# A change to a kernel

A Trainium2 kernel in raw Bass. Each change is traced through the code before it is run; then its result is given, and at the end why.

## The inputs

From the reference program:

~~~python
D_MODEL = 1024
BATCH = 1
SEQ = 256
DEPTH = 2
N_MIXERS = 2
N_MLA_LAYERS = (DEPTH + 1) // 2
N_SB_LAYERS = DEPTH // 2
BLOCK_Q = 128
EPS = 1e-6
MLA_HEADS = 8
MLA_Q_LORA = 384
MLA_KV_LORA = 256
MLA_NOPE = 128
MLA_ROPE = 64
MLA_V = 128
ROPE_THETA = 10000.0
POS_OFFSET_MAX = 4096
SB_HEADS = 8
SB_HEAD_DIM = D_MODEL // SB_HEADS
MEM_LEN = 256
MEM_HEADS = 4
MEM_HEAD_DIM = 128
D_FF = 4 * D_MODEL
NEG_BIG = -1e30
N_A_LAYERS = DEPTH // 2
N_B_LAYERS = DEPTH - N_A_LAYERS
ALPHA = (2.0 * DEPTH) ** 0.25
BETA = (8.0 * DEPTH) ** -0.25
LN_EPS = 1e-5
NEG_INF = -1e30
RET_HEADS = 4
RET_QK_DIM = D_MODEL // RET_HEADS
RET_V_DIM = 2 * D_MODEL // RET_HEADS
RET_CHUNK = 128
RET_IN = 2 * RET_HEADS * RET_QK_DIM + 2 * RET_HEADS * RET_V_DIM
NSA_HEADS = 16
NSA_GROUPS = 4
NSA_REP = NSA_HEADS // NSA_GROUPS
NSA_HEAD_DIM = D_MODEL // NSA_HEADS
N_BRANCH = 3
CMP_STRIDE = 16
CMP_LEN = 2 * CMP_STRIDE
CMP_HIDDEN = 256
SLC_BLOCK = 64
SLC_TOPK = 16
WINDOW = 512
Q_BLOCK = 128
def setup_inputs(seed=0):
    out = dict(first_inputs(seed))
    for name, value in second_inputs(seed + 1).items():
        if name != "x":
            out[name + "_2"] = value
    return out
def setup_inputs(seed=0):
    import zlib
    import numpy as np
    out = dict(_drawn_inputs(seed))
    spreads = {}
    factors = {'norm_mix': 3.725,
     'norm_cross': 8.0,
     'norm_mem': 7.554,
     'mla_g_q': 8.0,
     'mla_g_kv': 5.909,
     'ada_b_2': 3.32,
     'kv_ada_b_2': 29.213,
     'cmp_pe_2': 8.0,
     'cmp_b1_2': 62.566}
    for name, (base, spread) in spreads.items():
        noise = np.random.default_rng([zlib.crc32(name.encode()), seed]).standard_normal(out[name].shape)
        drawn = base * np.exp(spread * noise) if base else spread * noise
        out[name] = jnp.asarray(drawn.astype(out[name].dtype))
    for name, factor in factors.items():
        out[name] = (out[name] * factor).astype(out[name].dtype)
    return out
~~~

## The kernel

This version passes the check below. Parts that the changes do not touch are left out, as marked.

~~~python
import concourse.bass as bass
import numpy as np
from concourse import mybir
from contextlib import ExitStack
F32 = mybir.dt.float32
F32R = mybir.dt.float32r
I32 = mybir.dt.int32
U32 = mybir.dt.uint32
ALU = mybir.AluOpType
ACT = mybir.ActivationFunctionType
AX_X = mybir.AxisListType.X
P = 128
D = 1024
C = D // P
T = 256
TB = T // P
MEM = 256
D_FF = 4 * D
FF = D_FF // P
DEPTH = 2
MLA_H, Q_LORA, KV_LORA, NOPE, ROPE = 8, 384, 256, 128, 64
# ... lines 22 to 24 left out
NSA_H, NSA_G, NSA_D = 16, 4, 64
CMP_STRIDE, CMP_LEN, CMP_HID = 16, 32, 256
N_CMP = T // CMP_STRIDE - 1
PEER_H, N_KEYS, TOPK = 8, 128, 16
HC = PEER_H * 2
ROPE_THETA = 10000.0
EPS, LN_EPS = 1e-6, 1e-5
# ... lines 32 to 50 stand in the diff
UNITS = first_units()
MODS = DEPTH * 48 + 16
def first_rows():
    start, n = {}, 0
    for name, count in (("mla", 4), ("cross0", 2), ("mlp0", FF), ("sb", C), ("cross1", 2), ("mlp1", FF),
                        ("retention", 2 * C), ("experts0", P), ("compression", 4), ("nsa", 4), ("experts1", P)):
        start[name] = n
# ... lines 58 to 65 stand in the diff
    eye = np.eye(P, dtype=f)
    iota = np.broadcast_to(np.arange(P, dtype=f), (P, P))
    q = part[:, None, None] + P * np.arange(TB)[None, :, None]
# ... lines 69 to 80 left out
    half = np.zeros((ROPE, ROPE), f)
# ... lines 82 to 99 left out
        decay.append(np.concatenate([near, far, near], axis=1) * RET_DK ** -0.5)
# ... lines 101 to 106 left out
    def up(self, k=1):
        self.n += k
        return self.n
def build(nc, I, out):
    with ExitStack() as ctx:
        def sb(name, shape, dt=F32):
            return ctx.enter_context(nc.sbuf_tensor(name, shape, dt))
        def sem(name):
            return ctx.enter_context(nc.semaphore(name))
        hT = sb("hT", [P, C, T])
        with ExitStack() as first_life:
            ring = first_life.enter_context(nc.sbuf_tensor("ring", [P, RING, PANEL], F32))
            xn = first_life.enter_context(nc.sbuf_tensor("xn", [P, C, T], F32))
            hot_rows = first_life.enter_context(nc.sbuf_tensor("hot_rows", [P, C, T], F32))
        tile_ring = sb("tile_ring", [P, RING, D])
        w_high = sb("w_high", [P, 2, D], F32R)
        w_low = sb("w_low", [P, 2, D], F32R)
        x_high = sb("x_high", [P, C, T], F32R)
# ... lines 125 to 131 stand in the diff
        c_act = sb("c_act", [P, C])
        cmp_w2 = sb("cmp_w2", [P, 2, 2, NSA_D])
        cmp_w2k = sb("cmp_w2k", [P, 2, 2, NSA_D])
        route = sb("route", [P, TB, 3, P])
# ... lines 136 to 142 stand in the diff
        mod_sums = nc.dram_tensor("mod_sums", (MODS // 2, P, 256), F32, kind="Internal").ap()
        ps = ctx.enter_context(nc.psum_tensor("ps", [P, 8, 512], F32))
# ... lines 145 to 149 left out
        ident, iota, ones, zeros = const(P), const(P), const(P), const(P)
# ... lines 151 to 155 left out
        V_GQ, V_GKV = 72, 75
# ... lines 157 to 163 stand in the diff
                n = int(np.prod(dims))
                ap = arena[:, pos[0]:pos[0] + n]
                pos[0] += n
                assert pos[0] <= P * T
                if len(dims) == 2:
                    ap = ap.rearrange("p (a b) -> p a b", b=dims[1])
                if len(dims) == 3:
                    ap = ap.rearrange("p (a b c) -> p a b c", b=dims[1], c=dims[2])
                return ap
            take.pos = pos
            return take
        mem = region(0)
# ... lines 176 to 182 left out
        oT = mem(16, T)
        sq = mem(16, T)
        shared_end = mem.pos[0]
        memT = mem(C, T)
# ... lines 187 to 199 left out
        h1 = hid(FF, T)
        assert hid.pos[0] <= shared_end - 16 * T
        mod_row = arena[0:1, 0:MODS * P]
# ... lines 203 to 209 stand in the diff
        VR = mem(TB, RET_H * RET_DV)
# ... lines 211 to 213 left out
        mem = region(shared_end)
# ... lines 215 to 225 left out
        mem = region(P * T // 2)
        pqT = mem(HC, T)
        keysT = mem(HC, N_KEYS)
# ... lines 229 to 237 left out
        half_f = mem(2, PEER_H * TOPK)
# ... lines 239 to 245 stand in the diff
        panel_used = sem("panel_used")
        unit_done = sem("unit_done")
        unit_taken = sem("unit_taken")
        operand_ready = sem("operand_ready")
        dve_step = sem("dve_step")
        act_step = sem("act_step")
# ... lines 252 to 258 stand in the diff
        modulated = sem("modulated")
# ... lines 260 to 277 left out
        hidden_ready = sem("hidden_ready")
# ... lines 279 to 285 stand in the diff
        sums_open = sem("sums_open")
        high_ready = sem("high_ready")
        low_ready = sem("low_ready")
        row_high = sem("row_high")
        act_sums = sem("act_sums")
        gate_stored = sem("gate_stored")
        routed = sem("routed")
        pick_exp = sem("pick_exp")
# ... lines 294 to 302 stand in the diff
            return ps[:, u % BANKS, :]
# ... lines 304 to 307 left out
        def _(sp):
# ... lines 309 to 312 left out
            def panels(count, issue, free):
                n0 = issued.n
# ... lines 315 to 335 left out
            def columns(w, count, width=256, chunks=C):
# ... lines 337 to 349 left out
            def stream_tiles(count, issue, free=None):
                n0 = split.n
# ... lines 352 to 362 left out
            def row_tiles(w, count, free=None):
                v = w.rearrange("(i p) d -> i p d", p=P)
                stream_tiles(count, lambda i, s: sp.dma_start(tile_ring[:, s, :], v[i]).then_inc(tile_loaded[s], 16), free)
            def column_tiles(w, n_units, col=0):
                v = w.rearrange("(c p) n -> p c n", p=P)
                def issue(i, s):
                    sp.dma_start(tile_ring[:, s, :].rearrange("p (c n) -> p c n", n=P),
                                 v[:, :, bass.ds(i * P + col, P)]).then_inc(tile_loaded[s], 16)
                stream_tiles(2 * n_units, issue)
                units.up(n_units)
            def rows(w, count):
                v = w.rearrange("(i c p) n -> i p c n", p=P, c=2)
                def issue(i, s):
                    sp.dma_start(ring[:, s, :].rearrange("p (c n) -> p c n", n=D),
# ... lines 377 to 402 stand in the diff
                sp.dma_start(ring[:, s, 0:C * n].rearrange("p (c n) -> p c n", n=n),
# ... lines 404 to 448 left out
            row_tiles(I["sb_w_o"][0], C)
            bare.up(C)
            panels_next()
# ... lines 452 to 465 stand in the diff
                panels_next()
            columns(I["ret_w_in_2"][0][:, 2 * D:4 * D], 8)
# ... lines 468 to 496 left out
            def issue_q(i, s):
                src = w_in[:, :, 512 * (i // 2):512 * (i // 2) + 512].rearrange("p c (e n) -> p c e n", e=2)
                dst = ring[:, s, :].rearrange("p (c r e d) -> p c r e d", r=2, e=2, d=NSA_D)
                for r in range(2):
                    for e in range(2):
                        col = P * (i % 2) + NSA_D * r
                        sp.dma_start(dst[:, :, r, e, :], src[:, :, e, col:col + NSA_D]).then_inc(loaded[s], 16)
            panels(4, issue_q, by_unit())
            units.up(4)
            def issue_gate(i, s):
                sp.dma_start(ring[:, s, 0:C * 48].rearrange("p (c n) -> p c n", n=48),
                             w_in[:, :, D:D + 48]).then_inc(loaded[s], 16)
# ... lines 509 to 511 left out
            def issue_wo(i, s):
                for e in range(2):
                    sp.dma_start(ring[e * NSA_D:(e + 1) * NSA_D, s, :].rearrange("p (c n) -> p c n", n=D),
                                 w_o[i // 2, e, :, 2 * (i % 2):2 * (i % 2) + 2, :]).then_inc(loaded[s], 16)
            panels(4, issue_wo, by_use())
# ... lines 517 to 529 stand in the diff
                v = w.rearrange("(c p) n -> p c n", p=P)
# ... lines 531 to 557 left out
            for l in range(DEPTH):
                modulation(I["ada_w_2"][l], 24)
            modulation(I["kv_ada_w_2"], 8)
# ... lines 561 to 571 stand in the diff
                wide = iota.unsqueeze(1).broadcast_to([P, 8, P])
                with pool.Fori(0, T // 16) as j:
# ... lines 574 to 578 left out
        def _(pe):
# ... lines 580 to 589 left out
            def open_unit():
                u = units.n
                units.up()
                if u >= BANKS:
                    pe.wait_ge(unit_taken, u - BANKS + 1)
                return u
            def all_taken():
                pe.wait_ge(unit_taken, units.n)
            def wait_operand():
                pe.wait_ge(operand_ready, operands.up())
# ... lines 600 to 617 left out
            def feature_major(src, chunks=C):
                def body(s, u):
                    w = ring[:, s, 0:chunks * 256].rearrange("p (c n) -> p c n", n=256)
                    for f in range(2):
                        for c in range(chunks):
                            mm = nc.tensor.matmul(ps[:, u % BANKS, f * T:(f + 1) * T], w[:, c, f * P:(f + 1) * P],
                                                  src[:, c, :], start=c == 0, stop=c == chunks - 1)
                    return mm
                return body
# ... lines 627 to 672 left out
            def products(dst, w_cols, a, x_chunk, first, last, **kw):
                nc.tensor.matmul(dst, w_high[:, a, w_cols], x_high[:, x_chunk, :], start=first, stop=last and bool(kw), **kw)
                nc.tensor.matmul(dst, w_high[:, a, w_cols], x_low[:, x_chunk, :], start=False, stop=last and bool(kw), **kw)
                return nc.tensor.matmul(dst, w_low[:, a, w_cols], x_high[:, x_chunk, :], start=False, stop=last, **kw)
            def split_columns(count):
                n0, u0 = split.n, units.n
# ... lines 679 to 690 left out
            def split_rows(src, count):
                open_sums(src)
                n0 = split.n
# ... lines 694 to 741 left out
            def weigh_causal(v):
                def body(k, pT, dst):
                    nc.tensor.matmul(dst[:, 0:T], v(k, 0), pT[:, 0:T], start=True, stop=True)
                    return nc.tensor.matmul(dst[:, P:T], v(k, 1), pT[:, T + P:2 * T], start=False, stop=True,
# ... lines 746 to 767 stand in the diff
                s = slot_ready()
                u = open_unit()
# ... lines 770 to 819 left out
            def mla_scores(h, dst):
                half = slice(ROPE * (h % 2), ROPE * (h % 2) + ROPE)
# ... lines 822 to 830 left out
            def modulations():
# ... lines 832 to 885 left out
            def layer_norm():
                for b in BANK_ORDER:
                    wait_operand()
                    for c in (2 * b, 2 * b + 1):
                        mm = nc.tensor.matmul(ps[:, 7, 0:T], ones, hT[:, c, :], start=c == 2 * BANK_ORDER[0],
                                              stop=c == 2 * BANK_ORDER[-1] + 1)
                mm.then_inc(mean_done, 1)
                for b in range(C // 2):
                    pe.wait_ge(squared, norms.n * C // 2 + b + 1)
                    for c in (2 * b, 2 * b + 1):
                        mm = nc.tensor.matmul(ps[:, 7, 0:T], ones, sq[:, c, :], start=c == 0, stop=c == C - 1)
                mm.then_inc(stats_done, 1)
                norms.up()
# ... lines 899 to 911 stand in the diff
                        u = open_unit()
                        for k in range(4):
                            n = 4 * i + k
                            mm = nc.tensor.matmul(bank(u)[:, k * P:(k + 1) * P], pqT[:, n, b * P:(b + 1) * P],
                                                  keysT[:, n, :], start=True, stop=True)
# ... lines 917 to 951 stand in the diff
                    u = open_unit()
                    for k in range(3):
                        mm = nc.tensor.transpose(bank(u)[:, k * P:(k + 1) * P], route[:, b, k, :], ident)
# ... lines 955 to 957 left out
                with pe.Fori(0, T // 16) as j:
                    for b in range(2):
                        pe.wait_ge(row_hot, j * 2 + (l * T // 8 + b + 1))
                        pe.wait_ge(col_hot, j * 2 + (l * T // 8 + b + 1))
                        for q in range(2):
                            u = u0 + 2 * b + q
                            pe.wait_ge(unit_taken, j * 4 + (u - BANKS + 1))
# ... lines 965 to 1017 left out
            for body in (feature_major(xn), token_major(xn), feature_major(xn), token_major(xn)):
# ... lines 1019 to 1024 stand in the diff
                nc.tensor.matmul(dst, ones[0:1, 0:blocks], b1_row[:, c, :], start=True, stop=False)
# ... lines 1026 to 1064 left out
            def nsa_item(i):
                pair, e, kind = i // 6, (i // 3) % 2, i % 3
                group = 2 * (pair // 4) + e
                return pair, e, kind, group, slice(e * NSA_D, (e + 1) * NSA_D)
            def nsa_scores(i, dst):
                pair, e, kind, g, half = nsa_item(i)
                for b in range(TB):
                    if kind == 2:
                        keys = kT_cmp[half, g * N_CMP:(g + 1) * N_CMP]
                        o = dst[:, b * N_CMP:(b + 1) * N_CMP]
                    else:
                        keys = (kT_slc, kT_win)[kind][half, g // 2, :]
# ... lines 1077 to 1085 left out
            def nsa_weigh(i, pT, dst):
                pair, e, kind, g, half = nsa_item(i)
# ... lines 1088 to 1096 left out
            attend(3 * NSA_H, 6, nsa_scores, nsa_turn, nsa_weigh)
            out_rows(4, oT, 2)
# ... lines 1099 to 1111 stand in the diff
            split, pairs, row_highs, opens = Count(), Count(), Count(), Count()
            A = nc.scalar.activation
# ... lines 1114 to 1160 left out
            def high_columns(count, u0, tail=None):
                n0, p0 = split.n, pairs.n
                def high(k, j, begun=True):
                    act.wait_ge(tile_loaded[k % RING], j * 32 + 16 * (n0 // RING + k // RING + 1))
                    if begun or k >= 2:
                        if k % 2 == 0:
                            act.wait_ge(tile_used, j * BANKS + (p0 + k // 2))
                        else:
                            act.wait_ge(unit_done, j * BANKS + (u0 + k // 2))
                    A(w_high[:, k % 2, :], tile_ring[:, k % RING, :], ACT.Copy).then_inc(high_ready, 1)
# ... lines 1171 to 1179 left out
                n_it = count // BANKS
# ... lines 1181 to 1187 left out
            def high_rows(src, count, rows0):
                n0, r0 = split.n, row_highs.n
                act.wait_ge(sums_open, opens.up())
                def chunk(k, j):
                    A(x_high[:, k % RING, :], src[:, j * RING + k, :], ACT.Copy).then_inc(row_high, 1)
                def body(j, begun=True, ahead=True):
                    for k in range(RING):
                        act.wait_ge(tile_loaded[k], j * 16 + 16 * (n0 // RING + 1))
                        if begun or k >= 2:
                            act.wait_ge(panel_used, j * RING + (rows0 + k - 1))
                        A(w_high[:, k % 2, :], tile_ring[:, k, :], ACT.Copy).then_inc(high_ready, 1)
# ... lines 1199 to 1201 left out
                n_it = count // RING
                body(0, False)
                if n_it > 2:
                    with act.Fori(1, n_it - 1) as j:
                        body(j)
# ... lines 1207 to 1217 stand in the diff
            exponentials(MLA_H, lambda i: T, True)
            opens.up()
            cross_and_mlp(0, UNITS["mlp0"], ROWS["mlp0"])
            deviation([D], eps_rms)
            deviation([D], eps_rms)
            act.wait_ge(unit_done, UNITS["sb"] + 4)
            high_columns(8, UNITS["sb"] + 4)
            for i in range(SB_H + 1):
                if i < SB_H:
                    a = items.n + i
                    act.wait_ge(exp_asked, a + 1)
                    A(fail[:, a % 2, :], fail[:, a % 2, :], ACT.Exp).then_inc(act_step, 1)
                    act.wait_ge(act_step, steps.up())
                    A(fail[:, a % 2, :], fail[:, a % 2, :], ACT.Ln, bias=1.0).then_inc(exp_done, 1)
# ... lines 1232 to 1240 left out
            def layer_norm(m=None, high=False):
                n = norms.up() - 1
                for b in range(C // 2):
                    act.wait_ge(centered, n * C // 2 + b + 1)
                    pair = slice(2 * b, 2 * b + 2)
                    A(sq[:, pair, :], hT[:, pair, :], ACT.Square).then_inc(squared, 1)
                deviation([D], eps_ln)
                if m is None:
                    return
                for c in range(C):
                    act.wait_ge(normed, n * C + c + 1)
                    by = dict(bias=shifts[:, n * C + c:n * C + c + 1], scale=mods[:, m + 8 + c:m + 9 + c])
                    ins = A((whole_x if high else xn)[:, c, :], hT[:, c, :], ACT.Identity, **by)
                    if high:
                        ins = A(x_high[:, c, :], hT[:, c, :], ACT.Identity, **by)
                    ins.then_inc(modulated, 1)
            def peer(l):
                high_columns(8, UNITS[f"route{l}"])
# ... lines 1259 to 1276 stand in the diff
                def tiles(j, ahead=True):
                    for k in range(BODY):
# ... lines 1279 to 1290 stand in the diff
                act.wait_ge(routed, l + 1)
                with act.Fori(n_it // 2, n_it - 1) as j:
                    tiles(j)
                tiles(n_it - 1, ahead=False)
                A(route[:, :, 2, :], route[:, :, 2, :], ACT.Exp).then_inc(pick_exp, 1)
                s0 = steps.n
                with act.Fori(0, T // 16) as j:
                    for b in range(2):
                        act.wait_ge(col_diff, j * 2 + (l * T // 8 + b + 1))
                        A(hot_col[:, b, :, :], hot_col[:, b, :, :], ACT.Abs).then_inc(act_step, 1)
                        act.wait_ge(act_step, j * 2 + (s0 + b + 1))
                        A(hot_col[:, b, :, :], hot_col[:, b, :, :], ACT.Relu, bias=1.0, scale=-1.0).then_inc(col_hot, 1)
# ... lines 1303 to 1305 left out
            act.wait_ge(unit_done, UNITS["retention"] + 8)
# ... lines 1307 to 1326 left out
        def _(v):
# ... lines 1328 to 1334 left out
            def take(count, op, n=1):
                if count >= 2 * BANKS and count % BANKS == 0:
                    u0 = units.n
                    with v.Fori(0, count // BANKS) as j:
                        for k in range(BANKS):
                            v.wait_ge(unit_done, j * BANKS + (u0 + k + 1))
                            op(j * BANKS + k, u0 + k).then_inc(unit_taken, 1)
                    units.up(count)
                else:
                    for i in range(count):
                        v.wait_ge(unit_done, units.up())
                        op(i, units.n - 1).then_inc(unit_taken, 1)
            def copy_pair(dst):
                return lambda i, u: V.tensor_copy(dst[:, bass.ds(i * 2, 2), :], bank2(u))
            def copy_tokens(dst):
                return lambda i, u: V.tensor_copy(dst[:, :, bass.ds(i * 256, 256)], bank2(u))
            def low_columns(count, op, done=unit_done, taken=unit_taken, looped=True):
                n0, u0 = split.n, units.n
# ... lines 1353 to 1365 left out
                n_it = count // BANKS
# ... lines 1367 to 1375 left out
            def low_rows(src, count):
                n0, r0 = split.n, row_highs.n
# ... lines 1378 to 1398 left out
            def operand(ins):
                operands.up()
                return ins.then_inc(operand_ready, 1)
# ... lines 1402 to 1412 left out
            def residual(panels):
                v.wait_ge(panel_used, bare.up(panels))
                for b in range(4):
                    pair = hT[:, 2 * b:2 * b + 2, :]
                    ins = V.tensor_tensor(pair, ps[:, 4 + b, :].rearrange("p (a t) -> p a t", t=T), pair, ALU.add)
# ... lines 1418 to 1466 left out
                items.up(n)
# ... lines 1468 to 1479 stand in the diff
            settle()
# ... lines 1481 to 1483 left out
            V.tensor_scalar(turns, pos_f, float(1.0 / (2 * np.pi)), None, ALU.mult).then_inc(dve_step, 1)
# ... lines 1485 to 1496 left out
            V.tensor_scalar(over, pos_f, float(np.pi / 2), float(-2 * np.pi), ALU.is_gt, ALU.mult).then_inc(dve_step, 1)
            settle()
            V.scalar_tensor_tensor(trig[:, 0, :], pos_f, float(np.pi / 2), over, ALU.add, ALU.add).then_inc(dve_step, 1)
            V.tensor_copy(trig[:, 1, :], pos_f).then_inc(dve_step, 1)
# ... lines 1501 to 1507 stand in the diff
            V.tensor_copy(kpe[0:ROPE, :], ps[0:ROPE, (units.n - 1) % BANKS, T:2 * T])
            V.tensor_copy(lat[:, 4, :], ps[:, (units.n - 1) % BANKS, 0:T]).then_inc(unit_taken, 1)
            v.wait_ge(unit_taken, units.n)
# ... lines 1511 to 1514 left out
            for c in range(QC + KVC):
                a = c >= QC
                ins = V.scalar_tensor_tensor(lat[:, c, :], lat[:, c, :], vecs[:, V_GQ + c:V_GQ + c + 1],
# ... lines 1518 to 1531 left out
            for i in range(5):
# ... lines 1533 to 1544 left out
                ins = V.tensor_tensor(dst, dst, pe_tmp[:, 0:T], ALU.add)
# ... lines 1546 to 1551 left out
            def modulations():
# ... lines 1553 to 1634 left out
            def layer_norm(g, n, panels, high=False):
                V.tensor_scalar(hT[:, :, :], hT[:, :, :], ALPHA, None, ALU.mult).then_inc(dve_step, 1)
                settle()
                v.wait_ge(panel_used, bare.up(panels))
                for b in BANK_ORDER:
                    for c in (2 * b, 2 * b + 1):
                        ins = V.scalar_tensor_tensor(hT[:, c, :], ps[:, 4 + b, (c % 2) * T:(c % 2 + 1) * T],
                                                     mods[:, g + c:g + c + 1], hT[:, c, :], ALU.mult, ALU.add)
                    operand(ins)
                v.wait_ge(operand_ready, operands.n)
                v.wait_ge(mean_done, means.up())
                V.tensor_scalar(rstd[:, T:2 * T], ps[:, 7, 0:T], 1.0 / D, None, ALU.mult).then_inc(dve_step, 1)
                settle()
                mean = rstd[:, T:2 * T].unsqueeze(1).broadcast_to([P, 2, T])
                for b in range(C // 2):
                    pair = hT[:, 2 * b:2 * b + 2, :]
                    V.tensor_tensor(pair, pair, mean, ALU.subtract).then_inc(centered, 1)
                v.wait_ge(std_ready, stds.up())
                V.reciprocal(rstd[:, 0:T], std[:, 0:T]).then_inc(dve_step, 1)
                settle()
                for c in range(C):
                    V.scalar_tensor_tensor(hT[:, c, :], hT[:, c, :], vecs[:, V_LNG + 8 * n + c:V_LNG + 8 * n + c + 1],
                                           rstd[:, 0:T], ALU.mult, ALU.mult).then_inc(normed, 1)
                if n < 3:
                    for c in range(C):
                        v.wait_ge(modulated, n * C + c + 1)
                        if high:
                            ins = V.tensor_tensor(x_low[:, c, :], whole_x[:, c, :], x_high[:, c, :].bitcast(F32), ALU.subtract)
                    if high:
                        operand(ins)
                v.wait_ge(normed, n * C + C)
# ... lines 1666 to 1675 stand in the diff
                def top16(src, value, index, n):
                    for half in range(2):
# ... lines 1678 to 1691 left out
                for b in range(TB):
# ... lines 1693 to 1719 left out
                    ins = V.tensor_tensor(route[:, b, 2, :].rearrange("p (h k) -> p h k", k=TOPK), pick_v,
# ... lines 1721 to 1802 left out
            for h in range(RET_H):
# ... lines 1804 to 1811 left out
                ins = V.tensor_tensor(own, own, gT[:, 4 * h:4 * h + 4, :], ALU.mult)
# ... lines 1813 to 1817 left out
            layer_norm(16, 0, 2 * C, high=True).then_inc(dve_step, 1)
            settle()
            peer(0)
            layer_norm(40, 1, P).then_inc(dve_step, 1)
            settle()
            for c in range(2):
                take(2, lambda i, u: V.tensor_copy(raw[:, c, 2 * i:2 * i + 2, :], bank2(u)))
            for kT, vt in ((kT_slc, v_slc), (kT_win, v_win)):
# ... lines 1826 to 1831 stand in the diff
                        half = slice(odd * NSA_D, (odd + 1) * NSA_D)
                        mine = g // 2 * 2 + (g % 2 ^ odd)
                        for part in range(2):
# ... lines 1835 to 1837 left out
                            ins = V.tensor_tensor(
# ... lines 1839 to 1856 left out
            def nsa_post(k):
                pair, e, kind = k // 6, (k // 3) % 2, k % 3
# ... lines 1859 to 1862 left out
            attend(3 * NSA_H, 6, nsa_pre, nsa_post, lambda k: oT[:, k // 6, :])
# ... lines 1864 to 1886 stand in the diff
~~~

## The check

Each version is built for the chip and then run in the instruction-level simulator with its race detector on. The run must end, and the outputs must be finite and agree with the reference within bounds. A version can fail by a data race, a semaphore race, a deadlock, NaN or inf, wrong values, a read of memory that it has not written, or a refusal by the build. The simulator fills memory that was never written with NaN and refuses most reads of bytes that still belong to an earlier tile.

## Change 1, to the kernel above

~~~diff
--- before.py
+++ after.py
@@ -32,19 +32,19 @@
 ALPHA = float((2.0 * DEPTH) ** 0.25)
 MASKED = -1e30
 LOWEST = -3.0e38
-VECTOR_ROWS = [
-    (0, 0, "norm_mix"), (0, 16, "norm_cross"), (0, 32, "norm_mem"), (0, 48, "norm_mlp"), (0, 64, "norm_final"),
-    (0, 72, "mla_g_q"), (0, 75, "mla_g_kv"), (1, 0, "ln_g_2"), (1, 32, "ln_b_2"), (1, 64, "kv_ada_b_2"),
-    (1, 80, "c_2"), (2, 0, "ada_b_2"),
+VECTOR_COLUMNS = [
+    (0, "norm_mix"), (16, "norm_cross"), (32, "norm_mem"), (48, "norm_mlp"), (64, "norm_final"),
+    (72, "mla_g_q"), (75, "mla_g_kv"), (128, "ln_g_2"), (160, "ln_b_2"), (192, "kv_ada_b_2"),
+    (208, "c_2"), (256, "ada_b_2"),
 ]
 RING = 4
 PANEL = 2048
 BANKS = 4
 def first_units():
     start, n = {}, 0
-    for name, count in (("setup", 9), ("mla", 24), ("cross0", 6), ("mlp0", 16), ("sb", 12),
-                        ("cross1", 6), ("modulations", 29), ("mlp1", 16), ("retention", 24), ("groups", 12), ("route0", 22),
-                        ("weigh0", T // 4), ("shared", 11), ("nsa", 5), ("route1", 22), ("weigh1", T // 4)):
+    for name, count in (("setup", 0), ("mla", 24), ("cross0", 6), ("mlp0", 16), ("sb", 12),
+                        ("cross1", 6), ("modulations", 29), ("mlp1", 16), ("retention", 24), ("groups", 12), ("route0", 18),
+                        ("weigh0", T // 4), ("shared", 11), ("nsa", 5), ("route1", 18), ("weigh1", T // 4)):
         start[name] = n
         n += count
     return start
@@ -58,8 +58,8 @@
         n += count
     return start
 ROWS = first_rows()
-TURNED_TILES = [2 * 2 * FF + 16 + C + 32 + 2 * C + 16]
-TURNED_TILES.append(TURNED_TILES[0] + 2 * P + 16)
+PEER_TILES = [2 * 2 * FF + 16 + C + 32 + 2 * C + 16]
+PEER_TILES.append(PEER_TILES[0] + 2 * P + 16)
 def shape_constants():
     f = np.float32
     part = np.arange(P)
@@ -125,7 +125,6 @@
         x_low = sb("x_low", [P, C, T], F32R)
         keep = sb("keep", [P, I["keep_const"].shape[1]])
         vecs = sb("vecs", [P, 3 * P])
-        pe_rows = sb("pe_rows", [2 * CMP_LEN, 2 * NSA_D])
         peT = sb("peT", [P, 2, CMP_LEN])
         mods = sb("mods", [P, MODS + 3 * C])
         shifts = mods[:, MODS:]
@@ -136,7 +135,6 @@
         spare = sb("spare", [P, 4 * T])
         slots = spare[:, 0:3 * T].rearrange("p (k t) -> p k t", t=T)
         spread = sb("spread", [P, 4 * T])
-        whole = (spread, spare)
         std, rstd = spread[:, 0:2 * T], spread[:, 2 * T:4 * T]
         small = sb("small", [P, 64])
         arena = sb("arena", [P, P * T])
@@ -157,7 +155,7 @@
         V_LNG, V_LNB, V_KVB, V_C = P, P + 32, P + 64, P + 80
         V_ADAB = 2 * P
         M_KV = 96
-        vec_rows = hot_rows[:, 0:2, :].rearrange("p a b -> p (a b)")[:, 0:3 * P].rearrange("p (a b) -> p a b", b=P)
+        vec_rows = hot_rows[:, 0:2, :].rearrange("p a b -> p (a b)")[:, 0:P].rearrange("p (a b) -> p a b", b=P)
         def region(start):
             pos = [start]
             def take(*dims):
@@ -203,7 +201,6 @@
         mod_rows = vec_rows[0:MODS, 0, :]
         whole_x = sq[:, 0:C, :]
         pos_i = sq.rearrange("p a b -> p (a b)")[:, 0:T].bitcast(I32)
-        x_rows = oT.rearrange("p a b -> p (a b)").rearrange("p (s f) -> p s f", s=4)
         mem = region(shared_end)
         gT = mem(16, T)
         ret_t = mem(2, 2 * T)
@@ -239,7 +236,8 @@
         hot_row = hot_rows[:, :, :].rearrange("p a b -> p (a b)").rearrange("p (b t n) -> p b t n", b=2, n=P)
         hot_col = xn[:, :, :].rearrange("p a b -> p (a b)").rearrange("p (b t n) -> p b t n", b=2, n=P)
         const_loaded = sem("const_loaded")
-        rows_loaded = sem("rows_loaded")
+        vecs_loaded = sem("vecs_loaded")
+        pe_loaded = sem("pe_loaded")
         x_loaded = sem("x_loaded")
         pos_loaded = sem("pos_loaded")
         loaded = [sem(f"loaded{s}") for s in range(RING)]
@@ -252,7 +250,6 @@
         stats_done = sem("stats_done")
         mean_done = sem("mean_done")
         std_ready = sem("std_ready")
-        vecs_cleared = sem("vecs_cleared")
         centered = sem("centered")
         squared = sem("squared")
         normed = sem("normed")
@@ -279,7 +276,6 @@
         silu_ready = sem("silu_ready")
         b1_loaded = sem("b1_loaded")
         cmp_ready = sem("cmp_ready")
-        u_turned = sem("u_turned")
         tile_loaded = [sem(f"tile_loaded{s}") for s in range(RING)]
         tile_used = sem("tile_used")
         keys_loaded = sem("keys_loaded")
@@ -294,9 +290,9 @@
         row_hot = sem("row_hot")
         col_diff = sem("col_diff")
         col_hot = sem("col_hot")
+        out_ready = sem("out_ready")
         stored = sem("stored")
         BANK_ORDER = (3, 0, 1, 2)
-        TURN_BANKS = (0, 2, 6)
         def turned(b):
             return ps[:, (6, 3)[b % 2], :]
         def bank(u):
@@ -377,26 +373,16 @@
                                  v[i]).then_inc(loaded[s], 16)
                 panels(count, issue, by_use())
                 bare.up(count)
+            sp.dma_start(hT[:, :, :], I["x"]).then_inc(x_loaded, 16)
             sp.dma_start(keep[:, :], I["keep_const"]).then_inc(const_loaded, 16)
+            sp.dma_start(vecs[:, :], I["vectors"]).then_inc(vecs_loaded, 16)
+            sp.dma_start(pos_i, I["positions"][0].partition_broadcast(P)).then_inc(pos_loaded, 16)
             sp.dma_start(first[:, :], I["first_const"]).then_inc(const_loaded, 16)
-            sp.wait_ge(vecs_cleared, 1)
-            def vector_rows(tile, start, name):
-                src = I[name].rearrange(" ".join("abc"[:len(I[name].shape)]) + " -> (" + " ".join("abc"[:len(I[name].shape)]) + ")")
-                src = src.rearrange("(r p) -> r p", p=P)
-                sp.dma_start(vec_rows[start:start + src.shape[0], tile, :], src).then_inc(rows_loaded, 16)
-            for tile, start, name in VECTOR_ROWS:
-                vector_rows(tile, start, name)
+            sp.dma_start(memT, I["mem"]).then_inc(x_loaded, 16)
+            sp.dma_start(peT[:, :, :], I["cmp_pe_2"]).then_inc(pe_loaded, 16)
+            sp.dma_start(cmp_w2[:, :, :, :], I["cmp_w2_2"]).then_inc(pe_loaded, 16)
             for twin in range(2):
-                sp.dma_start(pe_rows[:, twin * NSA_D:(twin + 1) * NSA_D],
-                             I["cmp_pe_2"].rearrange("c l d -> (c l) d")).then_inc(rows_loaded, 16)
-            sp.dma_start(x_rows[:, 0:2, :], I["x"][0].rearrange("(b p) d -> p b d", p=P)).then_inc(x_loaded, 16)
-            sp.dma_start(x_rows[:, 2:4, :], I["mem"][0].rearrange("(b p) d -> p b d", p=P)).then_inc(x_loaded, 16)
-            sp.dma_start(pos_i, I["positions"][0].partition_broadcast(P)).then_inc(pos_loaded, 16)
-            w2 = I["cmp_w2_2"].rearrange("c (f p) d -> p c f d", p=P)
-            sp.dma_start(cmp_w2[:, :, :, :], w2).then_inc(rows_loaded, 16)
-            for twin in range(2):
-                sp.dma_start(cmp_w2k[:, :, twin, :], w2[:, 0, :, :]).then_inc(rows_loaded, 16)
-            units.up(1 + 8)
+                sp.dma_start(cmp_w2k[:, :, twin, :], I["cmp_w2_2"][:, 0, :, :]).then_inc(pe_loaded, 16)
             dkv = I["mla_w_dkv"][0].rearrange("(c p) n -> p c n", p=P)
             def issue_dkv(i, s):
                 n = 256 if i < 2 else 192
@@ -452,14 +438,10 @@
             cross_and_mlp(1)
             def peer(l):
                 column_tiles(I["peer_w_q_2"][l], 8)
-                keys = I["peer_keys_2"][l].rearrange("h c n d -> n (h c) d")
                 sp.wait_ge(unit_done, units.n - 7)
-                for a in range(2):
-                    sp.dma_start(whole[a][:, :].rearrange("p (k d) -> p k d", d=P),
-                                 keys[:, 8 * a:8 * a + 8, :]).then_inc(keys_loaded, 16)
-                units.up(4)
+                sp.dma_start(keysT, I["peer_keys_2"][l]).then_inc(keys_loaded, 16)
                 units.up(8)
-                row_tiles(I["peer_u_2"][l], P, lambda i: (u_turned, i + (l * P + 1)))
+                row_tiles(I["peer_u_2"][l], P)
                 row_tiles(I["peer_v_2"][l], P)
                 bare.up(P)
                 units.up(2 + T // 4)
@@ -517,13 +499,12 @@
             bare.up(4)
             tiles_next()
             peer(1)
-            units.up(4)
-            sp.wait_ge(unit_taken, units.n)
-            sp.dma_start(out[0].rearrange("(b p) d -> p b d", p=P), x_rows[:, 0:2, :]).then_inc(stored, 16)
-            sp.wait_ge(stored, 16)
+            for half in range(2):
+                sp.wait_ge(out_ready, half + 1)
+                sp.dma_start(out[:, 4 * half:4 * half + 4, :], hT[:, 4 * half:4 * half + 4, :]).then_inc(stored, 16)
+            sp.wait_ge(stored, 32)
         @block.gpsimd
         def _(pool):
-            nc.gpsimd.memset(vec_rows[:, :, :], 0.0).then_inc(vecs_cleared, 1)
             pool.wait_ge(c_ready, 1)
             done = Count()
             def modulation(w, count):
@@ -561,11 +542,11 @@
             pool.dma_start(ret_const, I["ret_const"]).then_inc(ret_loaded, 16)
             pool.wait_ge(const_loaded, 32)
             for l in range(DEPTH):
-                n0 = TURNED_TILES[l]
-                with pool.Fori(0, P // 2) as j:
-                    for a in range(2):
-                        pool.wait_ge(high_ready, j * 2 + (n0 + a + 1))
-                        nc.gpsimd.tensor_tensor(w_low[:, a, :], whole[a][:, :], w_high[:, a, :].bitcast(F32),
+                n0 = PEER_TILES[l]
+                with pool.Fori(0, P // RING) as j:
+                    for k in range(RING):
+                        pool.wait_ge(high_ready, j * RING + (n0 + k + 1))
+                        nc.gpsimd.tensor_tensor(w_low[:, k % 2, :], tile_ring[:, k, :], w_high[:, k % 2, :].bitcast(F32),
                                                 ALU.subtract).then_inc(low_ready, 1)
                 u0 = UNITS[f"weigh{l}"]
                 pool.wait_ge(unit_taken, u0)
@@ -746,22 +727,6 @@
                                             skip_group_check=True)
                 return body
             pe.wait_ge(const_loaded, 32)
-            pe.wait_ge(rows_loaded, 16 * (len(VECTOR_ROWS) + 5))
-            u = open_unit()
-            for a in range(3):
-                nc.tensor.transpose(bank(u)[:, a * P:(a + 1) * P], vec_rows[:, a, :], ident)
-            nc.tensor.transpose(bank(u)[:, 384:384 + 2 * CMP_LEN], pe_rows[:, :],
-                                ident[0:2 * CMP_LEN, 0:2 * CMP_LEN]).then_inc(unit_done, 1)
-            pe.wait_ge(x_loaded, 32)
-            for which in range(2):
-                for i in range(4):
-                    u = open_unit()
-                    for a in range(2):
-                        for b in range(TB):
-                            c = 2 * i + a
-                            mm = nc.tensor.transpose(bank(u)[:, a * T + b * P:a * T + (b + 1) * P],
-                                                     x_rows[:, 2 * which + b, c * P:(c + 1) * P], ident)
-                    mm.then_inc(unit_done, 1)
             squares([range(C)])
             wait_operand()
             for i in range(3):
@@ -899,13 +864,7 @@
             def peer(l):
                 wait_operand()
                 split_columns(8)
-                pe.wait_ge(keys_loaded, 32 * (l + 1))
-                for i in range(4):
-                    u = open_unit()
-                    for k in range(4):
-                        n = 4 * i + k
-                        mm = nc.tensor.transpose(bank(u)[:, k * P:(k + 1) * P], whole[n // 8][:, n % 8 * P:(n % 8 + 1) * P], ident)
-                    mm.then_inc(unit_done, 1)
+                pe.wait_ge(keys_loaded, 16 * (l + 1))
                 all_taken()
                 for b in range(TB):
                     for i in range(4):
@@ -917,35 +876,18 @@
                         mm.then_inc(unit_done, 1)
                 all_taken()
                 t0, n0 = l * P, split.n
-                BODY = 2 * RING
-                n_it = P // BODY
-                def turn(k, j):
-                    pe.wait_ge(tile_loaded[k % RING], j * 32 + 16 * (n0 // RING + k // RING + 1))
-                    if k >= BODY:
-                        pe.wait_ge(low_ready, j * BODY + (n0 + k - 1))
-                    for c in range(C):
-                        mm = nc.tensor.transpose(ps[:, TURN_BANKS[k % BODY % 3] + c // 4, (c % 4) * P:(c % 4 + 1) * P],
-                                                 tile_ring[:, k % RING, c * P:(c + 1) * P], ident)
-                    mm.then_inc(u_turned, 1)
-                def multiply(k, j, begun):
-                    a = k % 2
-                    pe.wait_ge(low_ready, j * BODY + (n0 + k + 1))
-                    if begun or k >= 2:
-                        pe.wait_ge(gate_stored, j * BODY + (t0 + k - 1))
-                    for c in range(C):
-                        mm = products(ps[:, 4 + a, 0:T], slice(c * P, (c + 1) * P), a, c, c == 0, c == C - 1)
-                    mm.then_inc(act_sums, 1)
-                def tiles(j, begun=True, ahead=True):
-                    for k in range(BODY):
-                        if k + 2 < BODY or ahead:
-                            turn(k + 2, j)
-                        multiply(k, j, begun)
-                turn(0, 0)
-                turn(1, 0)
+                def tiles(j, begun=True):
+                    for k in range(RING):
+                        a = k % 2
+                        pe.wait_ge(low_ready, j * RING + (n0 + k + 1))
+                        if begun or k >= 2:
+                            pe.wait_ge(gate_stored, j * RING + (t0 + k - 1))
+                        for c in range(C):
+                            mm = products(ps[:, 4 + a, 0:T], slice(c * P, (c + 1) * P), a, c, c == 0, c == C - 1)
+                        mm.then_inc(act_sums, 1)
                 tiles(0, begun=l > 0)
-                with pe.Fori(1, n_it - 1) as j:
+                with pe.Fori(1, P // RING) as j:
                     tiles(j)
-                tiles(n_it - 1, ahead=False)
                 split.up(P)
                 wait_operand()
                 for b in range(TB):
@@ -1019,6 +961,7 @@
                 stream(1, body)
             wait_operand()
             pe.wait_ge(b1_loaded, 16)
+            pe.wait_ge(pe_loaded, 64)
             blocks = NSA_G * N_CMP
             for c in range(2):
                 dst = ps[0:blocks, 4 + c, 0:CMP_HID]
@@ -1099,13 +1042,6 @@
             layer_norm()
             peer(1)
             layer_norm()
-            wait_operand()
-            for b in range(TB):
-                for i in range(2):
-                    u = open_unit()
-                    for k in range(4):
-                        mm = nc.tensor.transpose(bank(u)[:, k * P:(k + 1) * P], hT[:, 4 * i + k, b * P:(b + 1) * P], ident)
-                    mm.then_inc(unit_done, 1)
         @block.scalar
         def _(act):
             stats, items, steps, relus = Count(), Count(), Count(), Count()
@@ -1207,11 +1143,12 @@
                 body(n_it - 1, ahead=False)
                 split.up(count)
                 row_highs.up(count)
-            act.wait_ge(unit_taken, 1)
+            act.wait_ge(vecs_loaded, 16)
             A(c_act[:, :], vecs[:, V_C:V_C + C], ACT.Silu).then_inc(c_ready, 1)
             act.wait_ge(trig_asked, 1)
             A(cosT, trig[:, 0, :], ACT.Sin)
             A(sinT, trig[:, 1, :], ACT.Sin).then_inc(trig_ready, 1)
+            act.wait_ge(const_loaded, 32)
             deviation([D], eps_rms)
             deviation([Q_LORA, KV_LORA], eps_rms)
             deviation([D], eps_rms)
@@ -1259,18 +1196,11 @@
                 t0, n0 = l * P, split.n
                 BODY = 2 * RING
                 n_it = P // BODY
-                def turned_tile(k):
-                    b = TURN_BANKS[k % BODY % 3]
-                    return ps[:, b:b + 2, :].rearrange("p a b -> p (a b)")
-                def copy(k, j, begun=True):
-                    act.wait_ge(u_turned, j * BODY + (t0 + k + 1))
-                    if begun or k >= 2:
-                        act.wait_ge(low_ready, j * BODY + (n0 + k - 1))
-                    A(whole[k % 2][:, :], turned_tile(k), ACT.Copy)
                 def high(k, j, begun=True):
+                    act.wait_ge(tile_loaded[k % RING], j * 32 + 16 * (n0 // RING + k // RING + 1))
                     if begun or k >= 2:
                         act.wait_ge(act_sums, j * BODY + (t0 + k - 1))
-                    A(w_high[:, k % 2, :], turned_tile(k), ACT.Copy).then_inc(high_ready, 1)
+                    A(w_high[:, k % 2, :], tile_ring[:, k % RING, :], ACT.Copy).then_inc(high_ready, 1)
                 def gelu(k, j):
                     act.wait_ge(act_sums, j * BODY + (t0 + k + 1))
                     A(gates[:, j * BODY + k, :], ps[:, 4 + k % 2, 0:T], ACT.Gelu_apprx_tanh).then_inc(gate_stored, 1)
@@ -1279,12 +1209,9 @@
                         if k + 2 < BODY or ahead:
                             high(k + 2, j)
                         gelu(k, j)
-                        if k + 3 < BODY or ahead:
-                            copy(k + 3, j)
+                act.wait_ge(unit_done, UNITS[f"route{l}"] + 8)
                 for k in range(2):
-                    copy(k, 0, begun=l > 0)
-                    high(k, 0, begun=l > 0)
-                copy(2, 0)
+                    high(k, 0, begun=False)
                 tiles(0)
                 with act.Fori(1, n_it // 2) as j:
                     tiles(j)
@@ -1468,12 +1395,6 @@
             def softmax_heads(n, scale, bias):
                 attend(n, 1, lambda i: soft_pre(i, scale, bias), soft_post,
                        lambda i: oT[:, i, :])
-            v.wait_ge(unit_done, units.up())
-            V.tensor_copy(peT[:, :, :],
-                          ps[:, 0, 384:384 + 2 * CMP_LEN].rearrange("p (c l) -> p c l", l=CMP_LEN))
-            V.tensor_copy(vecs[:, :], ps[:, 0, 0:384]).then_inc(unit_taken, 1)
-            take(4, copy_pair(hT))
-            take(4, copy_pair(memT))
             v.wait_ge(pos_loaded, 16)
             v.wait_ge(const_loaded, 32)
             V.tensor_copy(pos_f, pos_i).then_inc(dve_step, 1)
@@ -1501,7 +1422,9 @@
             settle(2)
             lim = 3.1415925
             V.tensor_scalar(trig, trig, lim, -lim, ALU.min, ALU.max).then_inc(trig_asked, 1)
+            v.wait_ge(x_loaded, 32)
             square(hT[:, :, :])
+            v.wait_ge(vecs_loaded, 16)
             operand(rms_apply(xn, hT, V_MIX))
             take(2, copy_pair(lat))
             v.wait_ge(unit_done, units.up())
@@ -1666,10 +1589,11 @@
                 for c in range(C):
                     ins = V.tensor_scalar(hT[:, c, :], hT[:, c, :], vecs[:, V_LNB + 8 * n + c:V_LNB + 8 * n + c + 1],
                                           None, ALU.add)
+                    if n == 3 and c % 4 == 3:
+                        ins.then_inc(out_ready, 1)
                 return ins
             def peer(l):
                 low_columns(8, copy_pair(pqT))
-                take(4, lambda i, u: V.tensor_copy(keysT[:, 4 * i:4 * i + 4, :], bank(u).rearrange("p (k n) -> p k n", n=P)))
                 for b in range(TB):
                     take(4, lambda i, u: V.tensor_copy(score[b][:, 4 * i:4 * i + 4, :], bank(u).rearrange("p (k n) -> p k n", n=P)))
                 v.wait_ge(unit_taken, units.n)
@@ -1826,6 +1750,7 @@
                 take(1, lambda i, u: V.tensor_copy(kT, bank2(u)))
                 take(1, lambda i, u: V.tensor_copy(vt, bank2(u)))
             v.wait_ge(unit_taken, units.n)
+            v.wait_ge(pe_loaded, 64)
             for c in range(2):
                 for g in range(NSA_G):
                     for odd in range(2):
@@ -1864,23 +1789,38 @@
             layer_norm(48 + 16, 2, 4, high=True).then_inc(dve_step, 1)
             settle()
             peer(1)
-            operand(layer_norm(48 + 40, 3, P))
-            for b in range(TB):
-                take(2, lambda i, u: V.tensor_copy(x_rows[:, b, 512 * i:512 * i + 512], bank(u)))
+            layer_norm(48 + 40, 3, P)
 NAMES = ["x", "mem", "positions", "norm_mix", "norm_cross", "norm_mem", "norm_mlp", "norm_final", "mla_w_dkv",
          "mla_g_q", "mla_g_kv", "mla_w_uq", "mla_w_ukv", "mla_w_o", "sb_w_qkv", "sb_w_o", "xa_w_q", "xa_w_kv",
          "xa_w_o", "mlp_w_in", "mlp_w_out", "c_2", "ada_w_2", "ada_b_2", "ln_g_2", "ln_b_2", "ret_w_in_2",
          "ret_w_o_2", "kv_ada_w_2", "kv_ada_b_2", "nsa_w_kv_2", "cmp_pe_2", "cmp_w1_2", "cmp_b1_2", "cmp_w2_2",
          "nsa_w_in_2", "nsa_w_o_2", "peer_w_q_2", "peer_keys_2", "peer_u_2", "peer_v_2"]
+def laid_out(inputs):
+    arrays = {name: np.ascontiguousarray(inputs[name]) for name in NAMES}
+    def feature_major(x):
+        return np.ascontiguousarray(x.reshape(-1, C, P).transpose(2, 1, 0))
+    columns = np.zeros((P, 3 * P), np.float32)
+    for start, name in VECTOR_COLUMNS:
+        rows = arrays.pop(name).reshape(-1, P)
+        columns[:, start:start + rows.shape[0]] = rows.T
+    arrays["vectors"] = columns
+    arrays["x"], arrays["mem"] = feature_major(arrays["x"]), feature_major(arrays["mem"])
+    pe = arrays["cmp_pe_2"].transpose(2, 0, 1)
+    arrays["cmp_pe_2"] = np.ascontiguousarray(np.concatenate([pe, pe], axis=0))
+    arrays["cmp_w2_2"] = np.ascontiguousarray(arrays["cmp_w2_2"].reshape(2, 2, P, NSA_D).transpose(2, 0, 1, 3))
+    arrays["peer_keys_2"] = np.ascontiguousarray(arrays["peer_keys_2"].transpose(0, 4, 1, 2, 3).reshape(DEPTH, P, HC, N_KEYS))
+    u = arrays["peer_u_2"].reshape(DEPTH, P, P, C, P).transpose(0, 1, 4, 3, 2)
+    arrays["peer_u_2"] = np.ascontiguousarray(u.reshape(DEPTH, P * P, D))
+    return arrays
 def kernel(**inputs):
     import concourse.bacc as bacc
     from concourse.bass_utils import run_bass_kernel_spmd
     nc = bacc.Bacc("TRN2", target_bir_lowering=False, num_devices=1)
-    arrays = {name: np.ascontiguousarray(inputs[name]) for name in NAMES}
+    arrays = laid_out(inputs)
     arrays.update(shape_constants())
     handles = {name: nc.dram_tensor(name, a.shape, mybir.dt.from_np(a.dtype), kind="ExternalInput").ap()
                for name, a in arrays.items()}
-    out = nc.dram_tensor("out", (1, T, D), F32, kind="ExternalOutput").ap()
+    out = nc.dram_tensor("out", (P, C, T), F32, kind="ExternalOutput").ap()
     build(nc, handles, out)
     result = run_bass_kernel_spmd(nc, [arrays], core_ids=[0])
-    return result.results[0]["out"]
+    return np.ascontiguousarray(result.results[0]["out"].transpose(2, 1, 0)).reshape(1, T, D)
~~~

### Trace

1. Hunks in order.
- `VECTOR_COLUMNS` replaces `VECTOR_ROWS`. `UNITS` has setup 9 to 0 and route 22 to 18. `TURNED_TILES` is renamed `PEER_TILES`.
- `pe_rows`, `whole`, `x_rows` and `TURN_BANKS` go. `vec_rows` shrinks to one 128-column tile.
- Semaphores `vecs_loaded`, `pe_loaded` and `out_ready` come; `rows_loaded`, `vecs_cleared` and `u_turned` go.
- SP loads `hT`, `vecs`, `memT`, `peT`, `cmp_w2`, `cmp_w2k` and `keysT` directly, and stores `hT` in two halves.
- Pool loses the memset; its low loop reads `tile_ring` in steps of four.
- PE loses the setup, key, tile and output transposes. ACT reads `tile_ring`. DVE loses the matching takes.
- The host gains `laid_out` and an output transpose.

2. Host layouts. `x.reshape(-1, C, P).transpose(2, 1, 0)` on 256x1024 gives (128, 8, 256), the shape of `hT` and `memT`. Vector columns: norms at 0 to 71, g_q at 72 to 74, g_kv at 75 and 76, ln_g 128 to 159, ln_b 160 to 191, kv_ada_b 192 to 207, c 208 to 215, ada_b 256 to 351. These match `V_LNG = P`, `V_LNB = P + 32`, `V_KVB`, `V_C` and `V_ADAB`.
`cmp_pe_2` is (c, l, d); transposed and doubled it is (128, 2, 32), as `peT` is. `cmp_w2_2` repeats the old "c (f p) d -> p c f d". Keys go (l,h,c,n,d) to (l,d,h,c,n), then 16x128, which is the n = (h c) order that PE indexes in `keysT[:, n, :]`.

3. `peer_u_2`: is the tile what the PE transpose used to make? `reshape(DEPTH, P, P, C, P).transpose(0, 1, 4, 3, 2)` puts u[i*128+e, c*128+p] at row i*128+p, column c*128+e. `row_tiles` loads 128 rows per tile, and `products` takes columns c*P to (c+1)*P with x chunk c. The contraction runs over p and the output partition is e, as before.

4. First reads of the new loads. `x_loaded` gets 32 from two DMAs, and DVE waits for 32 before `square(hT)`, which covers `memT` too. `vecs_loaded` 16 is awaited by ACT before `c_act` and by DVE before `rms_apply`. `pe_loaded` gets 4 x 16 = 64; PE waits for 64 before the compression and DVE before reading `peT`. Each wait is for the whole sum, so no partial count can satisfy it, as the Trainium skill's DMA page asks of completion counts.
ACT used to learn of the constants through `unit_taken`; now `act.wait_ge(const_loaded, 32)` stands before the first `deviation`.

5. Does the early DMA into `memT` strike something live? `memT` formerly received its data before the position and trig work and was live through MLA, so later writers there were already disjoint from it. `pos_i` lies in `sq`, allocated before `memT`. The place of `first` is left out, but `first` was loaded before the old copies too, and MLA had to coexist with `memT`.

6. The removed memset: `mod_rows` is `vec_rows[0:MODS, 0, :]` with 112 rows. Its later writer is left out, but `hot_rows` shares bytes with `x_low` (three freed tensors of 32, 8 and 8 KiB are replaced by 16, 8, 8, 8 and 8), so the zeros could not have lasted past mlp0 anyway.

7. Unit counts. Setup's nine opens, nine takes and SP's `units.up(1 + 8)` all leave. Route is now 8 columns + 8 scores + 2 route transposes = 18; SP adds 8 + 8 + 2 + 64 = 82 = 18 + T//4. New starts: sb 46, retention 109, route0 145, weigh0 163, route1 243, weigh1 261.
Does parity matter? Weigh0 moves from bank 176%4 = 0 to 163%4 = 3, and weigh1 from 2 to 1. Printed consumers use `bank(u)` or `bank2(u)` for one unit, and the weigh loop waits for each unit singly. The DVE consumer of the weigh units is left out; a read spanning two banks there would break, but no printed line shows one. For the first units, `open_unit` skips the wait for u below 4, so 0 to 2 need none.

8. `keysT` is now written by DMA in the arena at 20480 to 22528. SP waits for `units.n - 7`, i.e. route0 + 1 = 146. That unit follows PE's `wait_operand`, which follows DVE's last `x_low` subtract in `layer_norm(high=True)`; reads of `whole_x` and retention data are finished. What remains of that norm touches `hT`. At l=1 the gates and NSA buffers are retired by the same chain. `gates` reach the upper half only after `routed`. PE waits for `keys_loaded` at 16, then 32. Ordered.

9. Expert tiles by hand, l=0: n0 = 128+16+8+32+16+16 = 216, a multiple of four. ACT waits for `unit_done` at 153, so all eight query units have consumed `w_high` and `w_low`. high(0) then waits for slot 0 at 16*(54+1), and high(1) for slot 1. Pool waits for `high_ready` at 217, subtracts into `w_low[0]`, and raises `low_ready` to 217. PE multiplies into bank 4 and `act_sums` becomes 1. high(2) waits for `act_sums` 1, gelu(0) for 1; PE's tile 2 waits for `gate_stored` 1. No cycle.
Middle, j=5 of ACT: high(9) waits for slot 1 at 160 + 16*(54+3), its 12th load in this stream, hence tile 49 - 4 = 45 = 40+5? Tile 49 is slot 1's 13th load, index 12.

10. Correction to 9: 160/16 = 10, plus 3, is 13 loads past 54, so tile 49 agrees exactly. PE's step of four uses j up to 31; its last tile waits for `low_ready` at 124+216+4 = 344 = 216+128. ACT's last body skips high(k+2) for k of 6 and 7, giving 128 highs against Pool's 32 x 4.
`w_low[k % 2]` is overwritten only after `high_ready` for k, itself after `act_sums` for k-2.

11. Reuse of `tile_ring`: the explicit `u_turned` free is dropped for the default of `stream_tiles`, whose body is left out. Other split streams with ACT and a low reader use that default, and Pool raises the same `low_ready` after its read. Pool's operands are SBUF only, hence legal under the rule that GpSimd cannot touch PSUM.

12. Output. In `layer_norm` n=3, c=3 and c=7 raise `out_ready`; SP stores halves at 1 and 2. VectorE's queue is strict FIFO per the Trainium skill's TensorE page, so chunks 0 to 2 precede 3. The PE reads of `hT` ended at `mean_done`. SP waits for `stored` 32. The host's transpose(2, 1, 0) restores (T, C, P).

13. Weighing. No printed line yields a fault. The riskiest new access is the `keysT` DMA into the shared arena, closed by `sp.wait_ge(unit_done, units.n - 7)`; the residual doubt is bank parity and the tile free condition in left-out code. The forecast is a pass.

Verdict before the run: it passes the check (chance of passing: 86 in 100).

### Result

The version passed the check. It also gave the right result on a Trainium2 chip.

## Why change 1 passed

A near version failed with a data race:

~~~text
RaceCondition: Single-core race (core 0)
WRITE(w_high) without proper synchronization with prior op READ(w_high) which is PE instruction #6186, but this WRITE is only synchronized with PE instructions through #6184.
Prior Instruction I-4564 :  PE Matmult out=[dt.float32@ps_set:[[4096, 128], [1, 256]]] in=[dt.float32r@x_low_set:[[2048, 128], [1, 256]], dt.float32r@w_high_set:[[2048, 128], [1, 128]]] start_tensor_calc=False stop_tensor_calc=False tile_size=(128, 128) tile_position=(0, 0) 
[cut]
~~~

From that version to this one:

~~~diff
--- before.py
+++ after.py
@@ -1210,4 +1210,5 @@
                             high(k + 2, j)
                         gelu(k, j)
+                act.wait_ge(unit_done, UNITS[f"route{l}"] + 8)
                 for k in range(2):
                     high(k, 0, begun=False)
~~~

The easiest place to break was the start of the expert tiles. The old ACT path could write `w_high` only after `copy(k, 0, ...)` had waited for `u_turned`. PE raised that after all eight query units and the score units, so the removed wait also protected the last query products.

The new `high(k, 0, begun=False)` skips the `act_sums` wait. It would keep only `tile_loaded`, a DMA count that says nothing about the last query products on PE. What orders it now is `act.wait_ge(unit_done, UNITS[f"route{l}"] + 8)`: 145 + 8 = 153 for l=0 and 243 + 8 = 251 for l=1. The eighth query unit must then have finished its reads of `w_high` and `w_low`. From k = 2 on, `act_sums` takes over.

The near version differs by that one line. Its message names a WRITE to `w_high` against PE instruction #6186, covered only through #6184. The reader I-4564 multiplies `w_high` by `x_low`, as the second line of `products` does. The writer is not printed; it is likely one of those two ACT copies, and the reader likely a last query product. The rule comes from the message: a write needs synchronization with the prior read by another engine. The Bass code gives it only through semaphores.

The trace in hindsight. Step 9 decided it: "ACT waits for `unit_done` at 153, so all eight query units have consumed `w_high` and `w_low`" is the line the near version lacked. Step 9's "12th load" is false: 49 // 4 = 12, so tile 49 is slot 1's 13th; step 10 corrects it. Step 10's "itself after `act_sums` for k-2" is false for k = 0 and 1, which have no such wait and rest on the `unit_done` line. Step 13 ranked `keysT` as riskiest, while the near run points at `w_high`. Steps 5, 7, 8 and 11 leaned on left-out lines (arena neighbours, the weigh consumer, the `gates` place, `stream_tiles`); the pass settles the bank-parity and tile-free doubts for this version. Only l=0 was traced by hand in the tiles.

To carry over. When a removed stage carried a wait, list the buffers that wait also protected, and check that the first unguarded trips of the new loop, here k = 0 and 1, still wait for the previous phase's last reader on the other engine.
